# A change to a kernel

A Trainium2 kernel in raw Bass. Each change is traced through the code before it is run; then its result is given, and at the end why.

## The inputs

From the reference program:

~~~python
D_MODEL = 1024
BATCH = 1
SEQ = 512
DEPTH = 2
DEC_BATCH = 8
DEC_SEQ = 4
PAST_LEN = 4096
PAGE_SIZE = 128
MIX_WIDTH = D_MODEL
H_GLA = 4
DV_GLA = (MIX_WIDTH // 2) // H_GLA
DK_GLA = DV_GLA // 2
GATE_RANK = 16
GATE_TEMP = 16.0
H_RET = 4
DK_RET = (MIX_WIDTH // 2) // H_RET
DV_RET = DK_RET
D_FF = ((8 * D_MODEL // 3 + 127) // 128) * 128
CHUNK = 64
ROPE_BASE = 10000.0
EPS = 1e-6
PROJ_SIZES = (H_GLA * DK_GLA, H_GLA * DK_GLA, H_GLA * DV_GLA, H_GLA * DV_GLA, GATE_RANK,
              H_RET * DK_RET, H_RET * DK_RET, H_RET * DV_RET, H_RET * DV_RET)
PROJ_COLS = sum(PROJ_SIZES)
kernel_name = "hymba_gla_retnet_macaron_step"
_drawn_inputs = setup_inputs
def setup_inputs(seed: int = 0) -> dict:
    key = jax.random.key(seed)
    ks = jax.random.split(key, 16)
    f = jnp.float32
    nrm = lambda k, shape, s: jax.random.normal(k, shape, f) * s
    return {
        "x_prompt": nrm(ks[0], (BATCH, SEQ, D_MODEL), 1.0),
        "x_sample": nrm(ks[1], (DEC_BATCH, DEC_SEQ, D_MODEL), 1.0),
        "state_gla": nrm(ks[2], (DEPTH, DEC_BATCH, H_GLA, DK_GLA, DV_GLA), 2.0),
        "state_ret": nrm(ks[3], (DEPTH, DEC_BATCH, H_RET, DK_RET, DV_RET), 2.0),
        "norm_g": 1.0 + nrm(ks[4], (DEPTH, 6, D_MODEL), 0.05),
        "w1_gu": nrm(ks[5], (DEPTH, D_MODEL, 2 * D_FF), D_MODEL ** -0.5),
        "w1_down": nrm(ks[6], (DEPTH, D_FF, D_MODEL), D_FF ** -0.5),
        "w2_gu": nrm(ks[7], (DEPTH, D_MODEL, 2 * D_FF), D_MODEL ** -0.5),
        "w2_down": nrm(ks[8], (DEPTH, D_FF, D_MODEL), D_FF ** -0.5),
        "w_in": nrm(ks[9], (DEPTH, D_MODEL, PROJ_COLS), D_MODEL ** -0.5),
        "w_a2": nrm(ks[10], (DEPTH, GATE_RANK, H_GLA * DK_GLA), GATE_RANK ** -0.5),
        "b_a": nrm(ks[11], (DEPTH, H_GLA * DK_GLA), 0.1),
        "gn_gla": 1.0 + nrm(ks[12], (DEPTH, H_GLA * DV_GLA), 0.05),
        "gn_ret": 1.0 + nrm(ks[13], (DEPTH, H_RET * DV_RET), 0.05),
        "w_out": nrm(ks[14], (DEPTH, MIX_WIDTH, D_MODEL), MIX_WIDTH ** -0.5),
    }
def setup_inputs(seed=0):
    import zlib
    import numpy as np
    out = dict(_drawn_inputs(seed))
    spreads = {}
    factors = {}
    for name, (base, spread) in spreads.items():
        noise = np.random.default_rng([zlib.crc32(name.encode()), seed]).standard_normal(out[name].shape)
        drawn = base * np.exp(spread * noise) if base else spread * noise
        out[name] = __import__('jax').numpy.asarray(drawn.astype(out[name].dtype))
    for name, factor in factors.items():
        out[name] = (out[name] * factor).astype(out[name].dtype)
    return out
~~~

## The kernel

This version passes the check below. Parts that the changes do not touch are left out, as marked.

~~~python
from contextlib import ExitStack
import concourse.bass as bass
from concourse import mybir
F32 = mybir.dt.float32
F32R = mybir.dt.float32r
U8 = mybir.dt.uint8
ALU = mybir.AluOpType
ACT = mybir.ActivationFunctionType
AX = mybir.AxisListType
P = 128
EPS = 1e-6
LN_EXP = "natural_log_exp_and_others"
# ... lines 13 to 18 left out
PLAIN_GROUPS = 3
TERM_INPUTS = (4, 5, 6, 0, 1, 2, 3)
C_ORDER = ("c11", "u2", "u3", "u4_c22", "c12", "c21")
# ... lines 22 to 34 left out
def trunk_kernel(nc, x_prompt, x_sample, state_gla, state_ret, norm_g, w1_gu, w1_down, w2_gu, w2_down,
# ... lines 36 to 48 left out
    FF = w1_down.shape[1]
    KF = FF // P
# ... lines 51 to 55 left out
    DOWN_KT = [(KF + UNITS - 1 - u) // UNITS for u in range(UNITS)]
# ... lines 57 to 81 left out
    TILE0 = 2 * PLAIN_GROUPS
    NPAIR = KF - TILE0
    TH = T // 2
    KH = KD // 2
    NTERM = len(TERM_INPUTS)
    FIRST_HIGH = 4
    LATE = (NTERM - FIRST_HIGH) * KH
    AWAY0, AWAY1 = KF - LATE, KF - 1
    NAWAY = AWAY1 - AWAY0
    assert NPAIR % 2 == 0 and LATE == 12
# ... lines 92 to 103 left out
    S = NCH
# ... lines 105 to 119 left out
    with ExitStack() as ctx:
# ... lines 121 to 133 left out
        raw = sb("raw", [P, UNITS, UNIT_KT, P])
# ... lines 135 to 164 left out
        h_lo, h_hi = overlay(("h_lo", [P, KF, T], F32R), ("h_hi", [P, KF, T], F32R))
        _, t_2 = overlay(("ahead_of_t_2", [P, (LATE + TILE0) * T], F32), ("t_2", [P, KH, TH], F32))
        _, xn = overlay(("ahead_of_xn", [P, (KF + 9) * T], F32), ("xn", [P, 4, KH, TH], F32))
# ... lines 168 to 198 left out
        sb("h_place", [P, 2 * KF * T])
# ... lines 200 to 251 left out
        gate_scaled, up_scaled = sig("gate_scaled", 2 * TILE0), sig("up_scaled", 2 * TILE0)
        gate_silu, h_prod = sig("gate_silu", 2 * TILE0), sig("h_prod", 2 * TILE0)
        xn_ready, t_ready = sig("xn_ready", 2 * KD), sig("t_ready", 2 * 4)
        xb_high, xb_ready = sig("xb_high", 2 * NTERM), sig("xb_ready", 2 * NTERM)
        pair_loaded = [sem(f"pair_loaded{u}") for u in range(UNITS)]
        sum_ready, term_high, term_done = sig("sum_ready", 2 * NPAIR * 4), sig("term_high", 2 * NPAIR * NTERM), sig("term_done", 2 * NPAIR * NTERM)
        outer_ready, inner_ready = sig("outer_ready", 2 * (3 * NPAIR - 1)), sig("inner_ready", 2 * (4 * NPAIR + 1))
        kept_ready, c_ready = sig("kept_ready", 2 * NPAIR), sig("c_ready", 2 * NPAIR * len(C_ORDER))
        pair_silu, h_made = sig("pair_silu", 2 * NPAIR), sig("h_made", 2 * NPAIR)
        sent_away, fetched = sem("sent_away"), [sem(f"fetched{i}") for i in range(3)]
        hh_ready, h_ready = sig("hh_ready", 2 * KF), sig("h_ready", 2 * KF)
        in_read = sig("in_read", NIN)
        z_ready, z_abs, z_min = sig("z_ready", 1), sig("z_abs", 1), sig("z_min", 1)
        z_exp, z_ln, log_gate, b_ready = sig("z_exp", 1), sig("z_ln", 1), sig("log_gate", 1), sig("b_ready", 1)
        swapped, rot_parts, rotated = sig("swapped", 2 * HR), sig("rot_parts", 2 * HR), sig("rotated", 2 * HR)
        silu_done = sig("silu_done", HA)
        diff_ready, exp_ready, prod_ready = sig("diff_ready", NL + 1), sig("exp_ready", NL + 2), sig("prod_ready", NL + 2)
        diag_prod = sig("diag_prod", 1)
        scores_ready, scores_taken, a_zeroed = sig("scores_ready", NL + 2), sig("scores_taken", NL + 2), sig("a_zeroed", 1)
        NSTEP = NCH + 1
        turned, v_tok_ready, k_tok_ready = sig("turned", NSTEP + 1), sig("v_tok_ready", NCH), sig("k_tok_ready", NCH)
        qd_ready, q_zeroed, q_masked = sig("qd_ready", NCH - 1), sig("q_zeroed", 1), sig("q_masked", 1)
        ret_scores, a_ret_ready = sig("ret_scores", NSTEP), sig("a_ret_ready", NSTEP)
        state_delta, state_ready = sig("state_delta", NCH), sig("state_ready", NCH)
        o_ready, o_sq, o_ms = sig("o_ready", NSTEP), sig("o_sq", NSTEP), sig("o_ms", NSTEP)
        o_log, o_root, o_normed = sig("o_log", NSTEP), sig("o_root", NSTEP), sig("o_normed", NSTEP)
        o_turned, o_gated = sig("o_turned", NSTEP), sig("o_gated", NSTEP - 1)
        first_copied, first_gated = sig("first_copied", 1), sig("first_gated", 1)
        rows_spread = sig("rows_spread", 1)
        k_decayed, k_high, k_low = sig("k_decayed", 1), sig("k_high", 1), sig("k_low", 1)
        v_high, v_low = sig("v_high", 2), sig("v_low", 2)
        v_masked, s_delta, s_updated = sig("v_masked", HA), sig("s_delta", HA), sig("s_updated", HA)
        states_stored, states_loaded = sem("states_stored"), sem("states_loaded")
        oh_ready, ol_ready = sig("oh_ready", 3 * HA), sig("ol_ready", 3 * HA)
        y_turned, y_copied, y_copied_dve = sem("y_turned"), sem("y_copied"), sem("y_copied_dve")
        stored = sem("stored")
        block = ctx.enter_context(nc.Block())
        def out_slot(h):
            return (h % 2, h // 2) if h < HG else ((h - HG) // 2, 2 + (h - HG) % 2)
        CONV = (slice(0, TA), slice(TA, TP), slice(TP, T))
        def head_gain(l, h):
            return vecs[:, bass.ds(l * HG + ((V_GLA if h < HG else V_RET - HG) + h), 1)]
        def wait(eng, signal, l, i):
            eng.wait_ge(signal.sem, signal.at(l, i))
        def split_slot(u, half):
            return 2 * (u % 2) + half
        def half_units(kt):
            return (0, 0, (kt + 1) // 2), (1, (kt + 1) // 2, kt // 2)
        UNIT_ORDER = tuple((u, half) for u in range(UNITS) for half in range(2))
        PAIR_ORDER = ((0, 0), (1, 0), (0, 1), (1, 1)) + UNIT_ORDER[4:]
        def wait_unit(eng, g, u):
            eng.wait_ge(split_used[split_slot(u, 1)], 2 * g + (u // 2 + 2))
        def plain_end(l, f):
            return l * GROUPS + UP[f] + PLAIN_GROUPS
        def wait_pair(eng, l, f, n, u):
            eng.wait_ge(pair_loaded[u], 16 * ((2 * l + f) * (NPAIR // 2) + n // 2 + 1))
        HIGH_ORDER = ((4, 6, 0, 1, 5, 2, 3), (0, 1, 2, 3, 4, 5, 6))
# ... lines 309 to 317 stand in the diff
            wait(eng, term_high, l, (f * NPAIR + n) * NTERM + HIGH_ORDER[n > 0].index(j))
        def wait_done(eng, l, f, n, j):
            wait(eng, term_done, l, (f * NPAIR + n) * NTERM + j)
        def wait_term(eng, l, f, n, j):
            if (n, j) in POOL_LOWS:
                wait(eng, outer_ready, l, f * len(POOL_LOWS) + POOL_LOWS.index((n, j)))
# ... lines 324 to 330 stand in the diff
            if n:
                wait_done(eng, l, f, n - 1, j)
            elif j < SPLIT_SLOTS:
                eng.wait_ge(split_used[j], 2 * plain_end(l, f) + 1)
            elif (l, f) != (0, 0):
                wait_done(eng, l, f - 1, NPAIR - 1, j)
        def term_source(n, j):
            gate, up = 2 * (n % 2), 2 * (n % 2) + 1
            for i, term in SUM_TERM.items():
                if term == j:
                    return sum_place(n, i)
            return {0: raw[:, gate, 0:KH, :], 1: raw[:, gate, KH:KD, :], 6: raw[:, up, KH:KD, :]}[j]
        def low_place(t):
            return h_lo[:, (t + LATE) % KF, :]
        def xb_source(c_):
            return t_2[:, :, :] if c_ == 6 else xn[:, {0: 0, 1: 1, 2: 3, 3: 2, 4: 0, 5: 2}[c_], :, :]
        def wait_away(eng, l, f, t):
            eng.wait_ge(sent_away, 16 * ((2 * l + f) * NAWAY + t - AWAY0 + 1))
        def wait_in_tile(eng, l, t):
            wait_unit(eng, l * GROUPS + (WIN + (t - 1) // UNITS), (t - 1) % UNITS)
        def y_buf(q):
            return y_out if q == 1 else y
        held_ends = [sum(DOWN_KT[:u + 1]) * 2 * P for u in HELD_UNITS]
        needs = [min(n for n, end in enumerate(held_ends) if end >= min((k + 1) * T, held_ends[-1])) for k in range(KD)]
        HELD_PLACE = {k: n for k, n in enumerate(needs) if k == 0 or n != needs[k - 1]}
        STATS_BEHIND = {(l, q): (l, q - 1) if q else (l - 1, 2) for l in range(DEPTH) for q in range(3) if l or q}
        def wait_x(eng, l, q, a, k):
            if l == 0 and q == 0:
                eng.wait_ge(x_ready.sem, a * (KP + 1) + k // 2 + 1)
            else:
                eng.wait_ge(x_ready.sem, X0 + (l * 3 + q - 1) * 2 * KP + a * KP + k // 2 + 1)
        THIRD_OWN, LAST_OWN = {2: w_third}, {2: w_third, 3: w_fourth}
        def weight_place(u, half, k0, n, keep, own=None):
            if own is not None:
                return own[:, k0:k0 + n, 0, :], own[:, k0:k0 + n, 1, :]
            if keep:
                at = sum(DOWN_KT[:u]) + k0
                return held[:, at:at + n, 0, :], held[:, at:at + n, 1, :]
            s = split_slot(u, half)
            return w_hi[:, s, 0:n, :], w_lo[:, s, 0:n, :]
        def ahead_of_wait(eng):
            eng.wait_ge(loaded, LOADS)
        YD = KD // 2
        W = YD * P
        X0 = KD + 1
        STATE_DMAS = (3 + QT + HR) * 16
        STATE_LOADS = (QT + HR) * 16
        LOADS = 5 * 16
        @block.sync
        def _(sp):
            sp.dma_start(cst[:, :], consts[:, 0:TAB0]).then_inc(loaded, 16)
            for c_ in range(NCH // 2):
                sp.dma_start(x_tok[:, c_, :], x_prompt[0, c_ * P:(c_ + 1) * P, :]).then_inc(x_loaded[c_], 16)
            def unit(g, u, rows, kt):
                sp.wait_ge(split_ready[split_slot(u, 1)], 2 * g + (u // 2 + 1))
                sp.sem_inc(units_issued, 1)
                sp.dma_start(raw[:, u, 0:kt, :], rows.rearrange("(k p) m -> p k m", p=P)).then_inc(raw_ready[u], 16)
            def k_parts(g, w, l, cols, kts):
                k0 = 0
                for u in range(UNITS):
                    unit(g, u, w[l, k0 * P:(k0 + kts[u]) * P, cols], kts[u])
                    k0 += kts[u]
            def load_next(l, f, n, e, w_gu, w_down):
                u = 2 * (n % 2) + e
# ... lines 395 to 401 stand in the diff
                if n < NPAIR:
                    col = (TILE0 + n) * P + e * FF
                    sp.dma_start(raw[:, u, :, :], w_gu[l, :, col:col + P].rearrange("(k p) m -> p k m", p=P))\
                        .then_inc(pair_loaded[u], 16)
                else:
                    k0 = sum(DOWN_KT[:u])
                    sp.dma_start(raw[:, u, 0:DOWN_KT[u], :],
                                 w_down[l, k0 * P:(k0 + DOWN_KT[u]) * P, 0:P].rearrange("(k p) m -> p k m", p=P))\
                        .then_inc(raw_ready[u], 16)
            def send_away(l, f, t):
                wait(sp, h_ready, l, f * KF + t)
                sp.dma_start(h_away[2 * l + f, :, t - AWAY0, :], low_away[:, :].bitcast(F32)).then_inc(sent_away, 16)
            def fetch(l, f, part):
                wait_done(sp, l, f, NPAIR - 1, part)
                t0, t1 = AWAY0 + part * KH, min(AWAY0 + (part + 1) * KH, AWAY1)
                wait_away(sp, l, f, t1 - 1)
                sp.dma_start(h_lo[:, t0 - AWAY0:t1 - AWAY0, :].bitcast(F32), h_away[2 * l + f, :, t0 - AWAY0:t1 - AWAY0, :])\
                    .then_inc(fetched[part], 16)
            def ffn(l, f, w_gu, w_down):
                with sp.Fori(0, PLAIN_GROUPS) as i:
                    for u in range(UNITS):
                        unit(l * GROUPS + UP[f] + i, u, w_gu[l, :, bass.ds(i * (2 * P) + (u // 2 * P + u % 2 * FF), P)], KD)
                for n in range(2):
                    for e in range(2):
                        load_next(l, f, n, e, w_gu, w_down)
                load_next(l, f, 2, 0, w_gu, w_down)
                for n in range(NPAIR):
                    load_next(l, f, n + 2, 1, w_gu, w_down)
                    if AWAY0 <= TILE0 + n - 1 < AWAY1:
                        send_away(l, f, TILE0 + n - 1)
                    if n + 3 < NPAIR + 2:
                        load_next(l, f, n + 3, 0, w_gu, w_down)
                for part in range(3):
                    fetch(l, f, part)
                with sp.Fori(1, DOWN_GROUPS // 2) as m:
                    k_parts(l * GROUPS + DOWN[f] + m, w_down, l, bass.ds(m * P, P), DOWN_KT)
                if f == 0:
                    wait_done(sp, l, f, NPAIR - 1, 6)
                    sp.dma_start(tab[:, :], consts[:, TAB0:]).then_inc(tables_loaded, 16)
                with sp.Fori(DOWN_GROUPS // 2, DOWN_GROUPS) as m:
                    k_parts(l * GROUPS + DOWN[f] + m, w_down, l, bass.ds(m * P, P), DOWN_KT)
            for l in range(DEPTH):
                ffn(l, 0, w1_gu, w1_down)
                for j, (_, col) in enumerate(IN_GROUPS):
                    for u in range(UNITS):
                        unit(l * GROUPS + (WIN + j), u, w_in[l, :, col + u * P:col + (u + 1) * P], KD)
                for j in range(OUT_GROUPS):
                    for u in range(UNITS):
                        unit(l * GROUPS + (WOUT + j), u, w_out[l, :, j * (UNITS * P) + u * P:j * (UNITS * P) + (u + 1) * P], KD)
                    if j == 0:
                        sp.wait_ge(in_read.sem, l * NIN + NIN)
                        for h in range(HR):
                            sp.dma_start(ret_state[:, h, :, :], state_ret[l, :, h].rearrange("b k v -> k b v"))\
                                .then_inc(states_loaded, 16)
                        for q in range(QT):
                            sp.dma_start(gla_state[:, q, :, :], state_gla[l, :, 2 * q:2 * q + 2]
# ... lines 458 to 460 left out
            sp.wait_ge(y_copied, 4)
            sp.dma_start(y_rows[:, 0:2, :], y_tok[:, 0:2, :]).then_inc(stored, 16)
            sp.wait_ge(y_copied, 6)
            sp.dma_start(y_rows[:, 2:4, 0:W], y_tok[:, 2:4, 0:W]).then_inc(stored, 16)
            sp.wait_ge(y_copied_dve, 2)
            sp.dma_start(y_rows[:, 2:4, W:2 * W], y_tok[:, 2:4, W:2 * W]).then_inc(stored, 16)
            sp.wait_ge(y_copied, 7)
            sp.wait_ge(y_copied_dve, 3)
            sp.dma_start(y_sample.rearrange("b t d -> (b t) d"), y_tok[0:TS, NCH, :]).then_inc(stored, 16)
            sp.wait_ge(stored, 4 * 16)
        @block.gpsimd
        def _(pool):
            for s in range(SPLIT_SLOTS):
                pool.sem_inc(split_ready[s], 2)
            pool.wait_ge(loaded, LOADS)
            def group(g, kts, order=UNIT_ORDER, keep=(), own={}):
                for i, (u, half) in enumerate(order):
                    _, k0, n = half_units(kts[u])[half]
                    hi, lo = weight_place(u, half, k0, n, u in keep, own.get(u))
                    pool.wait_ge(hi_split, g * (2 * UNITS) + (i + 1))
                    pool.tensor_tensor(lo, raw[:, u, k0:k0 + n, :], hi.bitcast(F32), ALU.subtract)\
                        .then_inc(split_ready[split_slot(u, half)], 1)
            def spread_sample(l):
                wait(pool, in_read, l, NIN - 1)
                for n, src, dst in ((HA, v_t, v_spread), (HR, k_r, k_spread[:, 0:HR, :]), (QT, k_dec, k_spread[:, HR:HR + QT, :])):
                    o = pool.tensor_copy(dst.rearrange("p h (o t) -> p h o t", o=QUADS),
                                         src[:, :, TP:T].rearrange("p h (o t) -> p h o t", o=1).broadcast_to([P, n, QUADS, TS]))
                o.then_inc(rows_spread.sem, 1)
            def mask_queries(l):
                pool.wait_ge(tables_loaded, 16 * l + 16)
                wait(pool, o_ready, l, NCH - 2)
                pool.sem_inc(mask_begun, 1)
                pool.memset(acc[:, :], 0.0)
                pool.memset(v_tok[:, 0], 0.0).then_inc(q_zeroed.sem, 1)
                wait(pool, q_zeroed, l, 0)
                q_decay = c("q_decay").rearrange("p (h b t) -> p h b t", h=HR, b=1)[:, :, :, 0:DS]
                for n, src, dst in ((QT, q_dec, q_gla_s), (HR, q_r, q_ret_s)):
                    for b0, nb in ((0, NS - 1), (NS - 1, 1)):
                        t0, at, step_ = TP + b0 * DS, b0 * (TS + DS), (TS + DS if nb > 1 else DS)
                        scale = q_decay if n == HR else ones[:, 0:n * DS].rearrange("p (h b t) -> p h b t", h=n, b=1)
                        o = pool.tensor_tensor(
                            dst[:, :, at:at + nb * step_].rearrange("p h (b t) -> p h b t", b=nb)[:, :, :, 0:DS],
                            src[:, :, t0:t0 + nb * DS].rearrange("p h (b t) -> p h b t", b=nb),
                            scale.broadcast_to([P, n, nb, DS]), ALU.mult)
                o.then_inc(q_masked.sem, 1)
            def term_low(l, f, n, j):
                wait_high(pool, l, f, n, j)
                pool.tensor_tensor(term_lo[j], term_source(n, j), term_hi[j].bitcast(F32), ALU.subtract)\
                    .then_inc(outer_ready.sem, 1)
            for l in range(DEPTH):
                for f in range(2):
                    group(l * GROUPS + UP[f], FULL_KT, UNIT_ORDER if l or f else PAIR_ORDER, own=THIRD_OWN)
                    with pool.Fori(1, PLAIN_GROUPS) as i:
                        group(l * GROUPS + UP[f] + i, FULL_KT)
                    for n, j in POOL_LOWS:
                        if j == 6 and n + 1 < NPAIR:
                            wait_sum(pool, l, f, n + 1, 1)
# ... lines 518 to 523 stand in the diff
                        group(l * GROUPS + DOWN[f] + i, DOWN_KT)
                    group(l * GROUPS + DOWN[f] + KD - 1, DOWN_KT, keep=HELD_UNITS)
                    if f == 0:
                        wait(pool, a_high, l, 0)
                        pool.tensor_tensor(a_w[:, :, GR:2 * GR], a_raw[:, :, :], a_w[:, :, 0:GR].bitcast(F32),
                                           ALU.subtract).then_inc(a_split.sem, 1)
                        group(l * GROUPS + WIN, FULL_KT, own=THIRD_OWN)
                        with pool.Fori(1, len(IN_GROUPS)) as i:
                            group(l * GROUPS + WIN + i, FULL_KT)
                        spread_sample(l)
                        mask_queries(l)
                        group(l * GROUPS + WOUT, FULL_KT)
                        group(l * GROUPS + WOUT + 1, FULL_KT, own=LAST_OWN)
        @block.tensor
        def _(pe):
            for s in range(SPLIT_SLOTS):
                pe.sem_inc(split_used[s], 1)
            def wait_split(g, u, half):
                pe.wait_ge(split_ready[split_slot(u, half)], 2 * g + (u // 2 + 3))
            def products(wh, wl, hi, lo, kx, bank, start, stop, parts=(0, 1), turn=0):
                for n, (w, v, k) in enumerate(((wh, hi, kx), (wh, lo, (kx + turn) % KF), (wl, hi, kx))):
                    for a in parts:
                        mm = pe.matmul(bank_part(bank, a), w, v[:, k, TOK[a]], start=(start and n == 0),
                                       stop=(stop and n == 2))
                return mm
            def unit(g, u, kt, hi, lo, k0, bank, first, last, before_k=None, halves=(0, 1), turn=0):
                for half, h0, n in half_units(kt):
                    if half not in halves:
                        continue
                    s = split_slot(u, half)
                    wait_split(g, u, half)
                    for k in range(n):
                        if before_k:
                            before_k(k0 + h0 + k)
                        mm = products(w_hi[:, s, k, :], w_lo[:, s, k, :], hi, lo, k0 + h0 + k, bank, first and h0 + k == 0,
                                      last and h0 + k == kt - 1, turn=turn)
                    mm.then_inc(split_used[s], 1)
            def keep_clock_up(n, bank):
                for _ in range(n):
                    pe.matmul(ps[:, bank, 0:2 * P], ones, cst[:, 0:2 * P], start=True, stop=True)
            def pre_stats(l, q):
                wait(pe, xsq_step, l, q * KP + KP - 1)
                for cols, place in STATS_PLACE:
                    mm = pe.matmul(place, ones, x_sq[:, 0, cols], start=True, stop=True)
                mm.then_inc(pre_sum.sem, 1)
            def up_chunk(g, par):
                for j in range(2):
                    unit(g, 2 * par + j, KD, xs_hi, xs_lo, 0, 4 * par + 2 * j, True, True)
            def late_sums(n, j):
                return [(n, SUM_TERM[i]) for i, bank in SUM_BANK[min(n, 2)].items() if bank == j and SUM_TERM[i] > j]
            def pair_terms(l, f, n):
                i = f * NPAIR + n
                for j, c_ in enumerate(TERM_INPUTS):
                    wait_term(pe, l, f, n, j)
                    if n == 0:
                        wait(pe, xb_ready, l, f * NTERM + j)
                        if j in (0, 4):
                            wait(pe, up_scaled, l, f * TILE0 + TILE0 - 2 + j // 4)
                    elif j == 0:
                        wait(pe, kept_ready, l, i - 1)
                    else:
                        wait_c(pe, l, f, n - 1, ("c11", "u2", "u4_c22", "u3", "c12", "c21")[j - 1])
# ... lines 586 to 635 left out
            def ffn(l, f):
# ... lines 637 to 639 left out
                elif l == 0:
# ... lines 641 to 644 left out
                for i in range(1, PLAIN_GROUPS):
                    for par in range(2):
                        wait(pe, up_scaled, l, f * TILE0 + 2 * i + par - 2)
                        up_chunk(g0 + i, par)
                for n in range(NPAIR):
                    pair_terms(l, f, n)
                wait_c(pe, l, f, NPAIR - 1, "u4_c22")
                def wait_h(k):
                    if not AWAY0 <= k < AWAY1:
                        wait(pe, h_ready, l, f * KF + k)
                    elif (k - AWAY0) % KH == 0:
# ... lines 656 to 761 left out
            def turn(l, c_):
# ... lines 763 to 767 left out
                elif c_ == 1:
                    wait(pe, o_normed, l, 0)
                elif c_ == 2:
# ... lines 771 to 899 left out
            def step(l, kind, c_):
                if kind == "turn":
                    turn(l, c_)
                elif kind == "scores":
# ... lines 904 to 1031 left out
        def _(act):
# ... lines 1033 to 1061 left out
            def pre_norm(l, q, first=0):
# ... lines 1063 to 1085 left out
                elif q == 1:
# ... lines 1087 to 1094 left out
            def plain_tile(l, f, t):
                wait(act, gate_scaled, l, f * TILE0 + t)
                act.activation(tmp[:, 0, :], tmp[:, 0, :], ACT.Silu).then_inc(gate_silu.sem, 1)
            def plain_high(l, f, t):
                wait(act, h_prod, l, f * TILE0 + t)
                act.activation(h_hi[:, t, :], tmp[:, 0, :], ACT.Copy).then_inc(hh_ready.sem, 1)
            def term_split(l, f, n, j):
                if j in (0, 1):
                    wait_pair(act, l, f, n, 2 * (n % 2))
                elif j == 6:
# ... lines 1105 to 1118 left out
            def keep(l, f, n):
                wait_done(act, l, f, n, 0)
                if n:
                    wait_c(act, l, f, n - 1, "u2")
                else:
                    wait(act, up_scaled, l, f * TILE0 + TILE0 - 1)
# ... lines 1125 to 1128 left out
            def pair_high(l, f, n):
                wait(act, h_made, l, f * NPAIR + n)
                act.activation(h_hi[:, TILE0 + n, :], tmp[:, 1, :], ACT.Copy).then_inc(hh_ready.sem, 1)
            def down_split(l, f, u, half):
                wait_done(act, l, f, NPAIR - 1, split_slot(u, half))
                split_high(l * GROUPS + DOWN[f], u, DOWN_KT, (half,))
            def pair_window(l, f, n):
                more = n + 1 < NPAIR
# ... lines 1137 to 1140 left out
                else:
# ... lines 1142 to 1145 left out
                    plain_tile(l, f, TILE0 - 1)
                    xb_split(l, f, 2)
                    plain_high(l, f, TILE0 - 1)
# ... lines 1149 to 1156 left out
            def up(l, f):
                act.preload_act_table(ACT.Silu)
                g = l * GROUPS + UP[f]
                for t in range(TILE0 - 1):
# ... lines 1161 to 1165 left out
                    elif t == 3:
                        xb_split(l, f, 6)
                    if t < TILE0 - 2:
# ... lines 1169 to 1172 left out
                for n in range(NPAIR):
                    pair_window(l, f, n)
                pair_high(l, f, NPAIR - 1)
# ... lines 1176 to 1183 left out
            def split_before(l, q, g0, m):
# ... lines 1185 to 1187 left out
                elif m + 2 == KD - 1:
                    split_high(g0 + (m + 2) // UNITS, (m + 2) % UNITS, FULL_KT, (0,), own=w_fourth)
            def split_behind(l, q, g0, m):
# ... lines 1191 to 1194 left out
                elif m + 2 < KD - 1:
                    split_high(g0 + (m + 2) // UNITS, (m + 2) % UNITS, FULL_KT, own=w_third if m + 2 == KD - 2 else None)
                elif m + 2 < KD:
# ... lines 1198 to 1259 left out
            def act_step(l, kind, c_):
# ... lines 1261 to 1271 left out
                elif kind == "squares":
# ... lines 1273 to 1279 left out
                elif kind == "root":
# ... lines 1281 to 1321 left out
            def store_sample_state(l, i):
# ... lines 1323 to 1327 left out
                elif h % 2:
# ... lines 1329 to 1421 left out
        def _(dve):
            def pre_low(l, q, a, k):
                wait(dve, xh_ready, l, (2 * q + a) * KD + k)
                dve.scalar_tensor_tensor(out=xs_lo[:, k, TOK[a]], in0=x[:, k, TOK[a]], scalar=gain(l, 2 * q, k),
                                         in1=xs_hi[:, k, TOK[a]].bitcast(F32), op0=ALU.mult, op1=ALU.subtract)\
                   .then_inc(xs_ready.sem, 1)
            def add_x_squares(l, q):
                for n, (to, frm, size, ready, step) in enumerate(((0, 2, 2, 1, None), (4, 6, 2, 3, None), (0, 4, 2, None, 1),
                                                                  (0, 1, 1, None, 2))):
                    if ready is not None:
                        wait(dve, xsq_ready, l, q * KP + ready)
                    if step is not None:
                        wait(dve, xsq_step, l, q * KP + step)
                    dve.tensor_tensor(x_sq[:, to:to + size, :], x_sq[:, to:to + size, :], x_sq[:, frm:frm + size, :], ALU.add)\
                       .then_inc(xsq_step.sem, 1)
            def plain_scale(l, f, t):
                u = 2 * (t % 2) + 1
                wait(dve, pre_ready, l, 2 * f)
                wait_unit(dve, l * GROUPS + UP[f] + t // 2, u)
                dve.tensor_tensor(tmp[:, 0, :], pair(u - 1), rstd_pre[:, :], ALU.mult).then_inc(gate_scaled.sem, 1)
                dve.tensor_tensor(tmp[:, 1, :], pair(u), rstd_pre[:, :], ALU.mult).then_inc(up_scaled.sem, 1)
            def plain_product(l, f, t):
                wait(dve, gate_silu, l, f * TILE0 + t)
                wait(dve, up_scaled, l, f * TILE0 + t)
                dve.tensor_tensor(tmp[:, 0, :], tmp[:, 0, :], tmp[:, 1, :], ALU.mult).then_inc(h_prod.sem, 1)
            def plain_low(l, f, t):
                wait(dve, hh_ready, l, f * KF + t)
                dve.tensor_tensor(low_place(t), tmp[:, 0, :], h_hi[:, t, :].bitcast(F32), ALU.subtract)\
                   .then_inc(h_ready.sem, 1)
                wait(dve, h_ready, l, f * KF + t)
            def norm_inputs(l, f):
                for k in range(KD):
                    half = slice(2 * (k // KH), 2 * (k // KH) + 2)
                    dve.scalar_tensor_tensor(out=xn[:, half, k % KH, :], in0=x[:, k, :].rearrange("p (h t) -> p h t", h=2),
                                             scalar=gain(l, 4 * f, k),
                                             in1=rstd_pre[:, :].rearrange("p (h t) -> p h t", h=2),
                                             op0=ALU.mult, op1=ALU.mult).then_inc(xn_ready.sem, 1)
            def xb_low(l, f, i):
                c_ = TERM_INPUTS[i]
                wait(dve, xb_high, l, f * NTERM + i)
                dve.tensor_tensor(xb[:, c_, 1], xb_source(c_), xb[:, c_, 0].bitcast(F32), ALU.subtract)\
                   .then_inc(xb_ready.sem, 1)
            def input_sum(l, f, i):
                if i == 1:
                    wait(dve, xn_ready, l, f * KD + KD - 1)
                    wait(dve, xb_ready, l, f * NTERM)
                    o = dve.tensor_tensor(xn[:, 0], xn[:, 1], xn[:, 0], ALU.subtract)
                elif i == 2:
                    wait(dve, t_ready, l, f * 4)
                    o = dve.tensor_tensor(t_2[:, :, :], xn[:, 3], xn[:, 0], ALU.subtract)
                elif i == 3:
                    o = dve.tensor_tensor(xn[:, 1], xn[:, 3], xn[:, 1], ALU.subtract)
                else:
                    wait(dve, t_ready, l, f * 4 + 1)
                    wait(dve, xb_ready, l, f * NTERM + 1)
# ... lines 1477 to 1486 stand in the diff
                    wait(dve, kept_ready, l, f * NPAIR + n - 1)
                else:
                    wait_c(dve, l, f, n - 1, "c11" if i == 1 else "u2")
            def term_sum(l, f, n, i):
                gate, up_ = 2 * (n % 2), 2 * (n % 2) + 1
                wait_pair(dve, l, f, n, gate)
                wait_pair(dve, l, f, n, up_)
                wait_place_read(l, f, n, i)
                a11, a12, a21, a22 = raw[:, gate, 0:KH, :], raw[:, gate, KH:KD, :], raw[:, up_, 0:KH, :], raw[:, up_, KH:KD, :]
                if i == 1:
                    o = dve.tensor_tensor(sum_place(n, 1), a21, a22, ALU.add)
                elif i == 2:
                    wait_sum(dve, l, f, n, 1)
                    o = dve.tensor_tensor(sum_place(n, 2), sum_place(n, 1), a11, ALU.subtract)
                elif i == 3:
                    o = dve.tensor_tensor(sum_place(n, 3), a11, a21, ALU.subtract)
                else:
                    wait_sum(dve, l, f, n, 2)
                    o = dve.tensor_tensor(sum_place(n, 4), a12, sum_place(n, 2), ALU.subtract)
                o.then_inc(sum_ready.sem, 1)
            def term_low(l, f, n, j):
                wait_high(dve, l, f, n, j)
                dve.tensor_tensor(term_lo[j], term_source(n, j), term_hi[j].bitcast(F32), ALU.subtract)\
                   .then_inc(inner_ready.sem, 1)
            def take_c(l, f, n, which):
                wait_done(dve, l, f, n, {"c11": 1, "u2": 2, "u3": 4, "u4_c22": 3, "c12": 5, "c21": 6}[which])
                if which == "c11":
                    wait(dve, kept_ready, l, f * NPAIR + n)
                    o = dve.tensor_tensor(tmp[:, 0, 0:TH], ps[:, 1, 0:TH], kept, ALU.add)
                elif which == "u2":
                    o = dve.tensor_tensor(u_2, ps[:, 2, 0:TH], kept, ALU.add)
                elif which == "u3":
                    wait_c(dve, l, f, n, "u2")
                    o = dve.tensor_tensor(u_3, ps[:, 4, 0:TH], u_2, ALU.add)
                elif which == "u4_c22":
                    wait_c(dve, l, f, n, "u3")
                    o = dve.tensor_tensor(tmp[:, :, TH:T], ps[:, 3:4, 0:TH].broadcast_to([P, 2, TH]),
                                          acc[:, :].rearrange("p (u t) -> p u t", u=2), ALU.add)
                elif which == "c12":
                    wait_c(dve, l, f, n, "u4_c22")
                    o = dve.tensor_tensor(tmp[:, 0, TH:T], ps[:, 5, 0:TH], tmp[:, 0, TH:T], ALU.add)
                else:
                    o = dve.tensor_tensor(tmp[:, 1, 0:TH], ps[:, 6, 0:TH], u_3, ALU.add)
                o.then_inc(c_ready.sem, 1)
            def pair_product(l, f, n):
                wait_c(dve, l, f, n, "c21")
                wait(dve, pair_silu, l, f * NPAIR + n)
                dve.tensor_tensor(tmp[:, 1, :], tmp[:, 1, :], tmp[:, 0, :], ALU.mult).then_inc(h_made.sem, 1)
            def pair_low(l, f, n):
                t = TILE0 + n
                wait(dve, hh_ready, l, f * KF + t)
                wait(dve, h_made, l, f * NPAIR + n)
                if t < AWAY0 or t == AWAY1:
                    if t == AWAY1:
                        wait_done(dve, l, f, NPAIR - 1, 2)
                    place = low_place(t)
                else:
                    if t > AWAY0:
                        wait_away(dve, l, f, t - 1)
                    place = low_away[:, :]
                dve.tensor_tensor(place, tmp[:, 1, :], h_hi[:, t, :].bitcast(F32), ALU.subtract).then_inc(h_ready.sem, 1)
            def pair_window(l, f, n):
                more = n + 1 < NPAIR
                if n:
                    take_c(l, f, n - 1, "c21")
                    pair_product(l, f, n - 1)
                    if more:
                        term_sum(l, f, n + 1, 3)
                    pair_low(l, f, n - 1)
                    take_c(l, f, n, "c11")
                    if more:
                        term_sum(l, f, n + 1, 1)
                        term_sum(l, f, n + 1, 2)
                    take_c(l, f, n, "u2")
                    if more:
                        term_sum(l, f, n + 1, 4)
                        term_low(l, f, n + 1, 2)
                        term_low(l, f, n + 1, 3)
                    take_c(l, f, n, "u3")
                    take_c(l, f, n, "u4_c22")
                    if more:
                        term_low(l, f, n + 1, 4)
                    take_c(l, f, n, "c12")
                    if more:
                        term_low(l, f, n + 1, 5)
                else:
                    plain_scale(l, f, TILE0 - 1)
                    xb_low(l, f, 3)
                    term_low(l, f, 0, 3)
# ... lines 1576 to 1589 stand in the diff
            def up(l, f):
                behind = {1: lambda: norm_inputs(l, f),
                          2: lambda: (xb_low(l, f, 0), xb_low(l, f, 1), input_sum(l, f, 1), input_sum(l, f, 2)),
                          3: lambda: (xb_low(l, f, 2), input_sum(l, f, 3), input_sum(l, f, 4))}
                for t in range(TILE0 - 1):
                    plain_scale(l, f, t)
                    plain_product(l, f, t)
# ... lines 1597 to 1603 stand in the diff
                for n in range(NPAIR):
                    pair_window(l, f, n)
                take_c(l, f, NPAIR - 1, "c21")
                pair_product(l, f, NPAIR - 1)
                pair_low(l, f, NPAIR - 1)
            def add_squares(l, q, m):
                if m == 0 or m == KD - 1:
                    return
                wait(dve, y_sq, l, Y_AT[q] + m)
                if m > 1:
                    wait(dve, acc_step, l, q * (KD - 2) + m - 2)
                cols = TOK[0] if q == 1 and m == KD - 2 else slice(0, T)
                dve.tensor_tensor(acc[:, cols], sq[:, 0, :] if m == 1 else acc[:, cols], sq[:, m % 2, cols], ALU.add)\
                   .then_inc(acc_step.sem, 1)
            def residual(l, q, pre=None):
                def wait_place(k):
                    if k in HELD_PLACE:
                        wait(dve, held_used, l, q // 2 * len(HELD_UNITS) + HELD_PLACE[k])
                for a in range(2):
                    n = TOK[a].stop - TOK[a].start
                    wait(dve, post_ready, l, 2 * q + a)
                    def scale_y(j):
                        yj = y_buf(q)[:, 2 * j:2 * j + 2, TOK[a]]
                        dve.tensor_tensor(yj, yj, acc[:, TOK[a]].rearrange("p (k t) -> p k t", k=1).broadcast_to([P, 2, n]),
                                          ALU.mult).then_inc(y_scaled.sem, 1)
                    def add_y(j):
                        wait(dve, y_scaled, l, (2 * q + a) * KP + j)
                        xj = x[:, 2 * j:2 * j + 2, TOK[a]]
                        dve.tensor_tensor(xj, xj, y_buf(q)[:, 2 * j:2 * j + 2, TOK[a]], ALU.add).then_inc(x_ready.sem, 1)
                    for j in (0, 2):
                        scale_y(j)
                        scale_y(j + 1)
                        add_y(j)
                        add_y(j + 1)
                        if pre is not None:
                            for k in range(j * 2, j * 2 + 4):
                                if a == 0 and q != 1:
                                    wait_place(k)
                                pre_low(*pre, a, k)
                if pre is not None:
                    add_x_squares(*pre)
            def take_tile(l, t):
                if t:
                    wait_in_tile(dve, l, t)
                else:
                    wait(dve, a_done, l, 0)
                src, r = pair(IN_BANK[t] // 2), rstd_pre[:, :]
                if t == 0:
                    dve.tensor_tensor(tmp[0:2 * GR, 0, :], src[0:2 * GR], r[0:2 * GR], ALU.mult).then_inc(in_read.sem, 1)
                    return
                kind, i = IN_GROUPS[(t - 1) // UNITS][0], (t - 1) % UNITS
                out = {"qk_a": qk_a, "v_a": v_t, "q_r": q_r, "k_r": k_r, "v_r": v_t, "g_a": g_t, "g_r": g_t}[kind]
# ... lines 1656 to 1670 left out
            def exponents(l, s):
                if s == "q":
                    return
                wait(dve, prod_ready, l, STEPS.index(s) - 1)
# ... lines 1675 to 1687 left out
            def products(l, s):
                queries, keys = qk_a[:, 0:QT, :], qk_a[:, QT:2 * QT, :]
                j = STEPS.index(s)
# ... lines 1691 to 1695 left out
                elif s == "k":
# ... lines 1697 to 1708 left out
            def take_scores(l, n):
# ... lines 1710 to 1713 left out
                for p in range(2):
# ... lines 1715 to 1730 left out
                    elif n == NL:
# ... lines 1732 to 1853 left out
            def mask_values(l, i):
# ... lines 1855 to 1857 left out
                elif i == 0:
# ... lines 1859 to 1878 left out
            def dve_step(l, kind, c_):
                if kind == "turn":
                    turn_keys(l, c_)
                elif kind == "scores":
                    decay_scores(l, c_)
                elif kind == "state":
                    update_states(l, c_)
                elif kind == "squares":
                    sum_squares(l, c_)
                elif kind == "root":
# ... lines 1889 to 2056 left out
    return tab, np.concatenate(parts, 1).astype(np.float32), [float(g) for g in gam]
# ... lines 2058 to 2080 left out
~~~

## The check

Each version is built for the chip and then run in the instruction-level simulator with its race detector on. The run must end, and the outputs must be finite and agree with the reference within bounds. A version can fail by a data race, a semaphore race, a deadlock, NaN or inf, wrong values, a read of memory that it has not written, or a refusal by the build. The simulator fills memory that was never written with NaN and refuses most reads of bytes that still belong to an earlier tile. The race detector takes semaphore waits and drains, with what follows from them, as order. Queue order serves between TensorE's matmuls and transposes, except in the row-tile case below; on another engine it does not order a compute instruction's write after an earlier compute instruction's read, whatever the distance. It also counts as data races, when nothing orders them, two engines on one PSUM bank and 32-partition quadrant, reads included; two matmuls from different row tiles of one tiling mode into one bank and quadrant; and two Pool instructions in which different Q7 cores both read or both write the same 16 partitions, the cores being counted from each operand's start partition. A wait on an engine's compute instruction covers its earlier compute instructions. Most reads of SBUF or PSUM bytes last written under another tensor's name are refused, padding included.

## Change 1, to the kernel above

~~~diff
--- before.py
+++ after.py
@@ -309,9 +309,9 @@
         DVE_LOWS = ((0, 4), (0, 6), (0, 5), (0, 2), (0, 3)) + tuple((n, j) for n in range(1, NPAIR) for j in (2, 3, 4, 5))
         POOL_LOWS = ((0, 0), (0, 1), (1, 0), (1, 1)) + tuple(
             (m, j) for n in range(1, NPAIR) for m, j in ((n, 6), (n + 1, 0), (n + 1, 1)) if m < NPAIR)
-        SUM_ORDER = (3, 1, 2, 4)
+        SUM_ORDER = ((3, 1, 2, 4), (1, 2, 4, 3), (3, 1, 2, 4))
         SUM_TERM = {1: 3, 2: 2, 3: 4, 4: 5}
-        SUM_BANK = ({1: 3, 2: 2, 3: 1, 4: 0}, {1: 3, 2: 2, 3: 7, 4: 4}, {1: 1, 2: 0, 3: 7, 4: 2})
+        SUM_BANK = ({1: 3, 2: 2, 3: 1, 4: 0}, {1: 7, 2: 2, 3: 3, 4: 4}, {1: 1, 2: 0, 3: 7, 4: 2})
         def sum_place(n, i):
             return ps[:, SUM_BANK[min(n, 2)][i], :].rearrange("p (k m) -> p k m", k=KH)
         def wait_high(eng, l, f, n, j):
@@ -324,7 +324,7 @@
             else:
                 wait(eng, inner_ready, l, f * len(DVE_LOWS) + DVE_LOWS.index((n, j)))
         def wait_sum(eng, l, f, n, i):
-            wait(eng, sum_ready, l, (f * NPAIR + n) * 4 + SUM_ORDER.index(i))
+            wait(eng, sum_ready, l, (f * NPAIR + n) * 4 + SUM_ORDER[min(n, 2)].index(i))
         def wait_c(eng, l, f, n, which):
             wait(eng, c_ready, l, (f * NPAIR + n) * len(C_ORDER) + C_ORDER.index(which))
         def wait_slot(eng, l, f, n, j):
@@ -395,7 +395,7 @@
                 if n < 2:
                     sp.wait_ge(split_ready[split_slot(u, 1)], 2 * plain_end(l, f) + (u // 2 + 1))
                 elif e == 0:
-                    wait_sum(sp, l, f, n - 2, 4)
+                    wait_sum(sp, l, f, n - 2, SUM_ORDER[min(n - 2, 2)][3])
                     wait_term(sp, l, f, n - 2, 1)
                 else:
                     wait_term(sp, l, f, n - 2, 6)
@@ -518,6 +518,8 @@
                         elif j == 6:
                             wait(pool, h_ready, l, f * KF + TILE0 + n - 1)
                         elif (n, j) == (1, 0):
+                            wait(pool, h_ready, l, f * KF + TILE0 - 1)
+                        elif (n, j) == (1, 1):
                             wait(pool, xb_ready, l, f * NTERM + NTERM - 1)
                         term_low(l, f, n, j)
                     with pool.Fori(0, DOWN_GROUPS - 1) as i:
@@ -1477,10 +1479,10 @@
                     o = dve.tensor_tensor(xn[:, 2], xn[:, 2], t_2[:, :, :], ALU.subtract)
                 o.then_inc(t_ready.sem, 1)
             def wait_place_read(l, f, n, i):
-                if n == 0 or (n, i) == (1, 3):
+                if n == 0 or (n, i) == (1, 1):
                     wait(dve, up_scaled, l, f * TILE0 + TILE0 - 2 + n)
                 elif n == 1:
-                    wait_c(dve, l, f, 0, {1: "u4_c22", 2: "u2", 4: "u3"}[i])
+                    wait_c(dve, l, f, 0, {3: "u4_c22", 2: "u2", 4: "u3"}[i])
                 elif i == 3:
                     wait_term(dve, l, f, n - 1, 4)
                 elif i == 2:
@@ -1576,14 +1578,16 @@
                     xb_low(l, f, 4)
                     plain_product(l, f, TILE0 - 1)
                     xb_low(l, f, 5)
+                    term_sum(l, f, 1, 1)
                     plain_low(l, f, TILE0 - 1)
                     take_c(l, f, n, "c11")
                     take_c(l, f, n, "u2")
+                    term_sum(l, f, 1, 2)
                     xb_low(l, f, 6)
                     take_c(l, f, n, "u3")
+                    term_sum(l, f, 1, 4)
                     take_c(l, f, n, "u4_c22")
-                    for i in SUM_ORDER:
-                        term_sum(l, f, 1, i)
+                    term_sum(l, f, 1, 3)
                     take_c(l, f, n, "c12")
                     for j in (2, 3, 4, 5):
                         term_low(l, f, 1, j)
@@ -1597,7 +1601,7 @@
                     plain_low(l, f, t)
                     if t in behind:
                         behind[t]()
-                for i in SUM_ORDER:
+                for i in SUM_ORDER[0]:
                     term_sum(l, f, 0, i)
                 for j in (4, 6, 5, 2):
                     term_low(l, f, 0, j)
~~~

### Trace

**Step 1. Hunks in order.**
- `SUM_ORDER` becomes one tuple per `min(n, 2)`. For n=1 the order is 1,2,4,3.
- `SUM_BANK[1]` swaps banks: sum 1 goes from bank 3 to 7, and sum 3 from 7 to 3.
- `wait_sum` indexes the new tuple on `sum_ready`.
- `load_next` waits for the last sum of pair n-2 before it refills `raw`.
- Pool: (1,0) now waits for `h_ready` of tile 5. (1,1) takes over the `xb_ready` wait.
- `wait_place_read`: the `up_scaled` case moves to (1,1), and sum 3 waits for `u4_c22`.
- DVE window 0: the four sums of pair 1 are spread between the other instructions.
- `up` iterates `SUM_ORDER[0]`.

**Step 2. Numbers.** D_FF is 22·128, so KF=22. KD=8, KH=4, TILE0=6, NPAIR=16 and LATE=12. T is 544 and TH is 272, so a term output of 272 fp32 fits one bank. A sum fills a bank exactly: 4·128 = 512 fp32. `take_c` reads term j's product from bank j, for 1 to 6. Plain tile 5 uses u=3, fed by `up_chunk` at banks 4 and 6, each chunk being a pair. Tile 5's up half is therefore banks 6 and 7.

**Step 3. Do the increments match the indices?** For n=1, DVE issues sums 1, 2, 4, 3. `SUM_ORDER[1].index` gives 0, 1, 2, 3 for them. With l=f=0 the pair's base index is 4, and four increments follow in that order. n=0 runs `SUM_ORDER[0]` = 3,1,2,4. For n≥2 the window issues 3, then 1,2, then 4, which matches entry 2. The per-pair total stays four, so later bases do not shift.

**Step 4. Is bank 7 free when sum (1,1) is written?** The write now stands after `plain_product(l, f, TILE0 - 1)`. Its wait is `up_scaled` at f·6+4+1 = f·6+5, the increment on the read of `pair(3)`. That read itself waited through `wait_unit` for PE. The pair terms of n=0 have their products in banks 0 to 6, and sums (0,i) lie in banks 0 to 3. Nothing printed touches bank 7 meanwhile. The bank argument given to `keep_clock_up` is in left-out lines.

**Step 5. Inputs of sum (1,1).** It reads `raw[:, 3]` in both halves, after `wait_pair` for units 2 and 3. SP issues those loads in the first `for n in range(2)` loop, waiting only on `split_ready` at 2·plain_end+2. Pool reaches that value from its initial 2 plus 2 per group. Of DVE window 0 only the `up_scaled` of `plain_scale` is needed, which DVE issues earlier, so moving the sum ahead of `plain_low` makes no cycle.

**Step 6. Sum (1,2), bank 2.** It waits for `c_ready` "u2" of pair 0, which covers the DVE read of bank 2 and, before that, PE's product 2. It then waits for sum (1,1), gives `sum_place(1,1) - a11`, and has one PSUM tensor input. For sum 1 and sum 3 both inputs are SBUF at partition 0. Operands are legal.

**Step 7. Sum (1,4), bank 4.** It waits for "u3", issued just above by `take_c(l, f, n, "u3")`, whose read of bank 4 is thereby complete. It also waits for sum 2. Bank 2 is not rewritten by PE early: term (1,2) requires `term_low(1,2)`, which DVE issues later than sum (1,4). A wait on that low covers the sum's read.

**Step 8. Sum (1,3), now bank 3.** It waits for "u4_c22", the reader of bank 3. It stands directly after that `take_c`. Sum (0,1), the bank's former tenant, was consumed before PE wrote product 3 of pair 0.

**Step 9. Will PE overwrite sum (1,3) before its readers finish?** Product (1,3) goes into bank 3, while the sum feeds term 4. `late_sums(1, 3)` is computed from the table: i=3 has bank 3 and `SUM_TERM[3]`=4 > 3, so it returns (1,4). For j=4 it returns (1,5); for j=2 nothing, since term 2 is waited for anyway. The place that consumes this list is left out, but n=0 already returns entries such as (0,4) for bank 1. The table change carries the new dependence with it.

**Step 10. Could that extra wait deadlock?** Term (1,4) needs the ACT high part, whose slot is free after product (0,4), and a DVE low in window 0 after `c12` of pair 0. `c12` needs product (0,5), which PE issues before any product of pair 1. The low of (1,4) does not need product (1,3). The ACT window's exact order is left out, but the passing version already required high (1,5), later in `HIGH_ORDER`, before product (1,4). No cycle is visible.

**Step 11. Reuse of bank 7 by sum (2,3).** `wait_place_read(2, 3)` still waits for term (1,4), while the bank now holds term 3's input. `HIGH_ORDER[1]` puts 3 before 4, and low (1,4) follows high (1,4). So ACT's read of bank 7 for term 3 precedes it. `DVE_LOWS` also puts low (1,3) before (1,4), and the wait covers that read and sum (1,2)'s read of bank 7. For n=3 and later, bank 7 again holds term 4's input.

**Step 12. ACT against DVE on one bank.** Sum 4 reads bank 2 while ACT may split term 2 from it; reads count as a conflict. The sum waits in `term_split` are left out. The order 2 then 4 between those sums is as before, so a wait that ordered term 2 behind sum 4 still does. A separate question is term 4: a wait on sum 4 alone formerly covered sum 3 and would no longer do so for n=1. A wait naming sum 3 would remain right. The printed lines do not decide which is used.

**Step 13. Refilling `raw`.** `load_next` for n=3, e=0 now waits for `SUM_ORDER[1][3]` = 3, the last DVE reader of `raw[:, 2]`, plus term (1,1). For e=1 it waits for term (1,6), whose Pool low waits for sum (2,1), issued after all sums of pair 1. For n=2 the index is 0 and the last sum is 4. For n=17 the clamp gives entry 2, whose last is 4. All covered.

**Step 14. Pool.** (1,0) reads `raw[:, 2, 0:KH]` and `term_hi[0]` after `wait_high`. The former `xb_ready` wait protected none of these bytes. `h_ready` at f·22+5 is incremented by `plain_low(5)`, which needs nothing from Pool's (1,0). (1,1) waits for `xb_low(6)`, which DVE reaches after `u2` of pair 0: PE products 0 to 2 depend on Pool's (0,0) and (0,1), earlier in Pool's queue. PE waits for each `xb_ready` itself at n=0, so no consumer relied on the old Pool wait.

**Step 15. DVE neighbours in window 0.** `plain_low` still ends with its own `h_ready` wait before `c11` overwrites `tmp[:, 0]`. The sums write only PSUM, so they cannot touch `tmp`, `t_2` or `xn`. Product (0,4), needed for `u3`, depends on `xb_low(4)`, which is earlier; `xb_low(6)` still precedes `u3`.

**Step 16. Weighing.** No printed line yields a certain fault. The riskiest new access is sum (1,3) in bank 3, ahead of PE's product (1,3); `SUM_TERM[i] > j` in `late_sums` closes it. What remains is ACT's unseen wait before splitting term (1,4), which would be a race if tied to sum 4 only. The forecast is that the version passes.

Verdict before the run: it passes the check (chance of passing: 82 in 100).

### Result

The version passed the check. It also gave the right result on a Trainium2 chip.

## Why change 1 passed

A near version failed with a data race:

~~~text
RaceCondition: Single-core race (core 0)
READ(raw) without proper synchronization with prior op WRITE(raw) that updates pair_loaded2 to 32, but this READ only waited on pair_loaded2 >= 16. The prior op is SDMA packets on HWDGE queue of SP (qSPDynamicHW) engines 0,1,2,3,4,5,6,7,8,9,10,11,12,13,14,15 (#21 on engine 0).
Prior Instruction I-111 :  SP DMACopy wait:S[outer_ready]>=4 out=[dt.float32@raw_set+2048:[[4096, 128], [128, 8], [1, 128]]] in=[dt.float32@in_w1_gu_dram_set+1152:[[5632, 128], [720896, 8], [1, 128]]] queue=qSPDynamicHW mode=Copy oob_is_err=True cce_op=AluOpType.bypass single_packet=False ant_dge_precooked=True  update:S[pair_loaded2]+=16
[cut]
~~~

From that version to this one:

~~~diff
--- before.py
+++ after.py
@@ -396,5 +396,5 @@
                     sp.wait_ge(split_ready[split_slot(u, 1)], 2 * plain_end(l, f) + (u // 2 + 1))
                 elif e == 0:
-                    wait_sum(sp, l, f, n - 2, 4)
+                    wait_sum(sp, l, f, n - 2, SUM_ORDER[min(n - 2, 2)][3])
                     wait_term(sp, l, f, n - 2, 1)
                 else:
~~~

For pair 1 the sums are now issued 1, 2, 4, 3, and `wait_sum` numbers them through `SUM_ORDER[min(n, 2)]`. Sum (1,3) computes `a11 - a21`, so it reads `raw[:, 2, 0:KH]` and `raw[:, 3, 0:KH]` after every other sum of the pair. The easiest break is the refill of unit 2 for pair 3. `load_next` now waits for `SUM_ORDER[min(n - 2, 2)][3]`, which is sum 3 when n=3.

The near version waited for sum 4, now third, so nothing held the refill behind sum (1,3). Its message fits. I-111 reads `in_w1_gu` at column 1152 = (6+3)·128 and writes `raw` at offset 2048 = 2·1024, unit 2. It raises `pair_loaded2` to 32, and its wait `outer_ready>=4` is Pool's low (1,1), fourth in `POOL_LOWS`. The read had waited only for 16, the load of pair 1. The message does not name it; sum (1,3) is likely.

The rule comes from the message and the check: a DMA write must be ordered behind the engine's earlier read by a wait or an explicit drain, or by what follows from them. Before the change sum 4 was last, so its wait covered sum 3. Unit 3 is still held by `wait_term(sp, l, f, n - 2, 6)`, whose Pool low first waits for sum (2,1), behind all sums of pair 1.

The trace in hindsight. The forecast was right. Step 13 decided it: it names sum 3 as the last DVE reader of `raw[:, 2]` and finds the refill waiting for it. Steps 9, 10 and 12 rested in part on left-out lines: the consumer of `late_sums`, the ACT window and the waits in `term_split`. The pass settles these for the simulator: no race on banks 2, 3 and 7 and no deadlock was found. The right result on the chip is a separate run. The printed lines still do not show which sum ACT waits for before term (1,4).

To carry over. When a change reorders the reads of a buffer that a DMA refills, check that the refill waits for the read that is now last, not for the one that used to be last.
